# A change to a kernel

A Trainium2 kernel in raw Bass. Each change is traced through the code before it is run; then its result is given, and at the end why.

## The inputs

From the reference program:

~~~python
D_MODEL = 1024
BATCH = 1
SEQ = 256
DEPTH = 2
D_CONV = D_MODEL // 2
D_POOL = D_MODEL // 2
CONV_K = 31
POOL_WINDOWS = (2, 4, 8, 16)
N_POOL_GROUPS = len(POOL_WINDOWS)
POOL_GROUP = D_POOL // N_POOL_GROUPS
POOL_OUT_GROUP = D_MODEL // N_POOL_GROUPS
N_BRANCHES = 2
D_IN = 2 * D_CONV + D_POOL + N_BRANCHES * D_MODEL
N_EXPERT_GROUPS = 4
EXPERTS_PER_GROUP = 8
N_EXPERTS = N_EXPERT_GROUPS * EXPERTS_PER_GROUP
TOP_K = 2
D_EXPERT = D_MODEL // 4
N_MOD = 6
EPS = 1e-6
HEAD_DIM = 64
N_HEADS = D_MODEL // HEAD_DIM
SWA_Q_HEADS = N_HEADS // 2
SWA_KV_HEADS = max(1, SWA_Q_HEADS // 4)
MOBA_HEADS = N_HEADS - SWA_Q_HEADS
SWA_WIDTH = SWA_Q_HEADS * HEAD_DIM
SWA_KV_WIDTH = SWA_KV_HEADS * HEAD_DIM
MOBA_WIDTH = MOBA_HEADS * HEAD_DIM
MIX_WIDTH = SWA_WIDTH + MOBA_WIDTH
IN_COLS = SWA_WIDTH + 2 * SWA_KV_WIDTH + 3 * MOBA_WIDTH
SWA_WINDOW = 128
SWA_BLOCK = 128
MOBA_BLOCK = 256
MOBA_TOPK = 3
MOBA_Q_CHUNK = 128
T5_BUCKETS = 32
T5_MAX_DIST = 128
N_MOD_2 = 9
def setup_inputs(seed=0):
    out = dict(first_inputs(seed))
    for name, value in second_inputs(seed + 1).items():
        if name != "x":
            out[name + "_2"] = value
    return out
def setup_inputs(seed=0):
    import zlib
    import numpy as np
    out = dict(_drawn_inputs(seed))
    spreads = {}
    factors = {'conv_b': 4.547,
     'conv_ln_g': 3.743,
     'conv_ln_b': 7.085,
     'b_conv_out': 5.677,
     'b_router_group': 27.118,
     'b_router_expert': 6.597,
     'mix_b_in_2': 5.396,
     'attn_sinks_2': 4.4,
     'group_gain_2': 7.184,
     'ada_b_2': 2.836}
    for name, (base, spread) in spreads.items():
        noise = np.random.default_rng([zlib.crc32(name.encode()), seed]).standard_normal(out[name].shape)
        drawn = base * np.exp(spread * noise) if base else spread * noise
        out[name] = __import__('jax').numpy.asarray(drawn.astype(out[name].dtype))
    for name, factor in factors.items():
        out[name] = (out[name] * factor).astype(out[name].dtype)
    return out
~~~

## The kernel

This version passes the check below. Parts that the changes do not touch are left out, as marked.

~~~python
import math
from contextlib import ExitStack
import numpy as np
import concourse.bass as bass
from concourse import mybir
F32 = mybir.dt.float32
F32R = mybir.dt.float32r
ALU = mybir.AluOpType
ACT = mybir.ActivationFunctionType
X = mybir.AxisListType.X
P = 128
T = 256
D = 1024
KD = D // P
TH = T // P
# ... lines 16 to 23 left out
GRP = 4
EPG = 8
NE = GRP * EPG
# ... lines 27 to 34 left out
UNITS_FF = 2816 // 256
RING = 4
# ... lines 37 to 39 left out
ARENA = 10560
WINDOWS_MAX = T // P
SLOTS = GRP * P
AHEAD = 3
WIN_1 = [3, 4, 5, 6, 7]
ADA_1 = [None] * AHEAD + [8, 10, 11, 14, 15]
# ... lines 46 to 51 stand in the diff
MIX_2, OUT_2 = [23, 24, 25], [26, 27, 28]
AHEAD_2 = [29, 31, 32]
FFN_2B = [30] + [33 + e for e in range(10)]
UNITS_2 = 40
assert UNITS_1 % RING == 0 and UNITS_2 % RING == 0
# ... lines 57 to 62 stand in the diff
NR_1 = 92
ROWS_2 = dict(ada=(0, 72), pre=(72, 24), post=(96, 24))
NR_2 = 120
ROWS_3 = dict(q=(0, 4), k=(4, 1), qb=(5, 4), kb=(9, 4), gain=(13, 8))
NR_3 = 21
# ... lines 68 to 74 stand in the diff
def build(nc, a, out, scratch):
    with ExitStack() as ctx:
        def sb(name, shape):
# ... lines 78 to 80 left out
        ring = sb("ring", [P, RING, BUF])
        x = sb("x", [P, KD, T])
        arena_at = nc.sbuf_base
        arena = sb("arena", [P, ARENA + 2 * KD * T])
# ... lines 85 to 100 left out
        cvec = sb("cvec", [P, 2 * KD])
# ... lines 102 to 108 left out
        before = sb("before", [P, P])
        ahead = sb("ahead", [P, AHEAD * AC])
        cnext = sb("cnext", [P, KD])
        most = ctx.enter_context(nc.sbuf_tensor("most", [1, 1], mybir.dt.int32))
        cslot = sb("cslot", [P, WINDOWS_MAX, NE])
        stat = sb("stat", [P, 4, 8])
        ps = ctx.enter_context(nc.psum_tensor("ps", [P, 8, 512], F32))
        wsp = nc.alloc_sbuf_tensor_at("wsp", [P, SPLITS, 2, PIECE], F32R, offset=arena_at)
        at = arena_at + 4 * SPLITS * 2 * PIECE
# ... lines 118 to 127 left out
        ga, at = carve(0, KD, T)
        gb, at = carve(at, KD, T)
        vpad, at = carve(at, KC, PAD + T)
        cv, at = carve(at, KC, T)
        sg, at = carve(at, KC, T)
        upad, at = carve(at, KC, UPAD + T)
        w1, at = carve(at, KC, UPAD + T)
        w2, at = carve(at, KC, UPAD + T)
        assert at <= ARENA
        hg, at = carve(0, WINDOWS_MAX, KD * SLOTS)
        hg = hg.rearrange("p w (k s) -> p w k s", k=KD)
        gsel, _ = carve(at, WINDOWS_MAX, TH * SLOTS)
        gsel = gsel.rearrange("p w (h s) -> p w h s", h=TH)
        yg, at = carve(at, WINDOWS_MAX, D)
        gselT, at = carve(at, WINDOWS_MAX, GRP * T)
        gselT = gselT.rearrange("p w (g t) -> p w g t", g=GRP)
        actT, at = carve(at, 2, WINDOWS_MAX * 2 * P)
# ... lines 145 to 150 stand in the diff
        qb, at = carve(at, 4, T)
        kb, at = carve(at, 4, T)
        vb, at = carve(at, TH, 2 * T)
        yT, at = carve(at, KD, T)
        sc, at = carve(at, 4, 384)
        pr, at = carve(at, 4, 384)
        pt, at = carve(at, 2, 384)
        assert at <= ARENA
        landed = [(sem(f"landed{i}"), sem(f"landed_low{i}")) for i in range(RING)]
        free = [(sem(f"free{i}"), sem(f"free_low{i}")) for i in range(RING)]
        small = [sem("small1"), sem("small2")]
        first_in, consts, init_t, init_v, bias_w, bias_r, bias_m, out_s, out_e, fin = (
            sem(n) for n in "first_in consts init_t init_v bias_w bias_r bias_m out_s out_e fin".split())
        arrived, all_in, layer_go = sem("arrived"), sem("all_in"), sem("layer_go")
        cleared = [sem(n) for n in NAMES] + [sem(n) for n in ("act_own", "dve_own", "pool_own", "pe_own")]
        S = Named(**{n: s for n, s in zip(NAMES, cleared)})
        act_own, dve_own, pool_own, pe_own = cleared[-4:]
        block = ctx.enter_context(nc.Block())
        class Own:
# ... lines 170 to 176 left out
            def link(self, ins):
                self(ins)
                self.wait()
        def turn(blk, l, unit):
            return l * ((UNITS_1, UNITS_2)[blk] // RING) + (0, L * UNITS_1 // RING)[blk] + unit // RING
        def wait_landed(eng, blk, l, unit, extra=0, parts=(0, 1)):
            for part in parts:
                eng.wait_ge(landed[unit % RING][part], (turn(blk, l, unit) + extra + 1) * (32, 16)[part])
        def release(eng, unit, parts=(0, 1)):
            for part in parts:
                eng.sem_inc(free[unit % RING][part], 1)
        def units_in(u):
            return u - 1 if u >= AHEAD else 1
        def boundary(eng, own, n, clears=False):
            eng.drain().then_inc(arrived, 1)
            if clears:
                eng.wait_ge(arrived, (n + 1) * 4)
                eng.sem_inc(all_in, 1)
# ... lines 195 to 200 left out
        def w3(unit):
            return ring[:, unit % RING, :].rearrange("p (g k n) -> p g k n", g=3, k=KD)
# ... lines 203 to 210 left out
        def split_part(slot, part, n, view=None):
# ... lines 212 to 219 left out
        def _(sp):
            def acquire(blk, l, unit, extra=0, parts=(0, 1)):
                for part in parts:
                    sp.wait_ge(free[unit % RING][part], turn(blk, l, unit) + extra + 1)
            def send(unit, i, dst, src):
                sp.dma_start(dst, src).then_inc(landed[unit % RING][i // 2], 16)
# ... lines 226 to 231 left out
            def ada_unit(blk, l, w, u, extra=0, col=None):
                unit = (ADA_1, ADA_2)[blk][u]
                acquire(blk, l, unit, extra)
                ada_columns(unit, w, l, slice(u * COLS, (u + 1) * COLS) if col is None else bass.ds(col, COLS))
            def ahead_unit(blk, l, u):
# ... lines 237 to 243 left out
                with sp.Else():
# ... lines 245 to 247 left out
                    else:
                        sp.sem_inc(landed[unit % RING][0], 32)
                        sp.sem_inc(landed[unit % RING][1], 16)
            def group_unit(blk, l, unit, w, groups):
# ... lines 252 to 254 left out
                for g, col in enumerate(groups):
                    cols = slice(col * 256, (col + 1) * 256)
                    last = g == len(groups) - 1
                    parts = ((0, KD),) if not last or len(groups) == 3 else (
# ... lines 259 to 270 left out
            def ffn_unit(l, f, unit, e, extra=0):
                acquire(1, l, unit, extra, (0,))
                for g, w in enumerate((a.ffn_w_gate_2, a.ffn_w_up_2)):
                    send(unit, g, w3(unit)[:, g], w[bass.ds(l, 1), f, :, bass.ds(e * 256, 256)].rearrange(
                        "a (k p) n -> p (a k) n", p=P))
                acquire(1, l, unit, extra, (1,))
                send(unit, 2, wdown(unit), a.ffn_w_down_2[bass.ds(l, 1), f, bass.ds(e * 256, 256), :].rearrange(
                    "a (k p) n -> p (a k) n", p=P))
# ... lines 279 to 289 left out
            with sp.Fori(0, L) as l:
# ... lines 291 to 311 left out
                sp.dma_start(rb[:, 0:GRP], a.b_router_group[lc, :].to_broadcast([P, GRP])).then_inc(small[0], 16)
                sp.dma_start(rb[:, GRP:NL], a.b_router_expert[lc, :].to_broadcast([P, NE])).then_inc(small[0], 16)
# ... lines 314 to 323 left out
                for u in (4, 5):
                    ada_unit(0, l, a.w_ada, u)
                for j in range(2):
                    group_unit(0, l, OUT_1[j], a.w_out, [2 * j, 2 * j + 1])
                for u in (6, 7):
                    ada_unit(0, l, a.w_ada, u)
                with sp.Fori(0, NE // RING - 1) as i:
                    for j in range(RING):
                        expert_unit(0, l, EXPERT_1[j], i * RING + j, i)
                for e in range(NE - RING, NE):
                    if e - (NE - RING) < AHEAD:
# ... lines 335 to 340 stand in the diff
                    sp.dma_start(dst, src).then_inc(small[1], 16)
                kp = "a (k p) -> (a k) p"
                put(stg[0:72, 0, :], a.ada_b_2[lc, :].rearrange(kp, p=P))
# ... lines 344 to 351 left out
                put(stg[13:21, 1, :], a.group_gain_2[lc, :].rearrange(kp, p=P))
                put(vbias[:, 0:P], mb[lc, 640:768].to_broadcast([P, P]))
                put(vbias[:, P:384], mb[lc, 1792:2048].to_broadcast([P, 256]))
# ... lines 355 to 362 stand in the diff
                        ffn_unit(l, 0, FFN_2A[2 + j], i * 4 + 2 + j, i * 2)
                ada_unit(1, l, a.ada_w_2, 11)
                ffn_unit(l, 0, FFN_2A[10], 10)
# ... lines 366 to 371 left out
                ffn_unit(l, 1, FFN_2B[0], 0)
# ... lines 373 to 384 left out
        def _(pe):
            own = Own(pe, pe_own)
            mm = nc.tensor.matmul
# ... lines 388 to 410 left out
            def thrice(dst, slot, n, w, v_hi, v_lo, start, stop):
                hi, lo = (w(split_part(slot, part, n)) for part in range(2))
# ... lines 413 to 415 left out
            def gate_up(at, count, ready=None):
                for q in range(4):
                    pe.wait_ge(S.wlo, count + q + 1)
                    for k in (2 * q, 2 * q + 1):
                        if ready is not None:
                            pe.wait_ge(S.hl, ready + k + 1)
                        for c in range(2):
                            for g in range(2):
                                last = thrice(ps[:, c, g * T:(g + 1) * T], (at + q) % SPLITS, q,
                                              lambda w: w[:, g, k % 2, c * P:(c + 1) * P],
# ... lines 426 to 433 stand in the diff
                    for d in range(KD):
                        last = thrice(ps[:, 4 + d // 2, d % 2 * T:(d % 2 + 1) * T], (at + c) % SPLITS, 4 + c,
                                      lambda w: w[:, d * P:(d + 1) * P],
                                      asp[:, slot, 0, c, :], asp[:, slot, 1, c, :],
                                      start=(first and c == 0 and d % 2 == 0), stop=(final and c == 1))
                    last.then_inc(S.wused, 1)
            def free_after(s, count, unit):
                pe.wait_ge(s, count)
                release(pe, unit)
            def free_behind(count, unit, following, first=False):
                pe.wait_ge(S.down, count)
                release(pe, unit, (0, 1) if first else (1,))
                if following is not None:
                    release(pe, following, (0,))
            def experts(l, nw):
# ... lines 449 to 459 stand in the diff
                                      w3(unit)[:, 0:2, k, :], start=(k == 0), stop=(k == KD - 1))
                    if k1 == KD:
                        last.then_inc(S.gu, 1)
                def turn_act(e):
# ... lines 464 to 466 left out
                    if e % EPG == 0 and e:
                        pe.wait_ge(S.xs, 4 * (e // EPG))
                    for w in range(nw):
# ... lines 470 to 472 left out
                    last.then_inc(S.at_t, 1)
                def down_slots(e):
                    unit = EXPERT_1[e]
                    wait_landed(pe, 0, l, unit, parts=(1,))
                    pe.wait_ge(S.at, e + 1)
                    if e % EPG == 0 and e:
                        pe.wait_ge(S.yg, e // EPG)
                    for w in range(nw):
                        for c in range(2):
                            for n in range(2):
                                last = mm(ps[:, 4 + 2 * w + n, :], actT[:, e % 2, w, c, :],
# ... lines 484 to 490 stand in the diff
                        pe.wait_ge(S.ada_mod, units_in(7) + (g > 0))
                    for p in range(4):
                        if 4 * g + p >= 2:
                            pe.wait_ge(S.xs, 4 * g + p - 1)
                        for c in range(2):
                            for w in range(nw):
                                at = (2 * p + c) * P
                                last = mm(ps[:, 3 - p % 2, c * T:(c + 1) * T], yg[:, w, at:at + P],
                                          gselT[:, w, g, :], start=(w == 0), stop=(w == nw - 1))
                        last.then_inc(S.sc_t, 1)
                up(0, 0, KD)
                for e in range(NE):
                    if e + 1 < NE:
                        up(e + 1, 0, KD // 2)
                    turn_act(e)
                    if e + 1 < NE:
                        up(e + 1, KD // 2, KD)
# ... lines 508 to 515 stand in the diff
            for b in range(3):
                release(pe, b)
            pe.wait_ge(first_in, 16 * 7)
            pe.wait_ge(consts, 4)
            pe.transpose(ps[:, 4, 0:24], stg[0:24, 0, :], ident[0:24, 0:24]).then_inc(init_t, 1)
            for k in range(KD):
                for hf in range(TH):
                    at = k * T + hf * P
                    last = pe.transpose(ps[:, at // 512, at % 512:at % 512 + P],
                                        tA.rearrange("p k t -> p (k t)")[:, hf * D + k * P:hf * D + (k + 1) * P],
# ... lines 526 to 541 left out
            with pe.Fori(0, L) as l:
# ... lines 543 to 548 left out
                for i in range(14):
                    u, g = divmod(i, 3)
                    unit = WIN_1[u]
                    if g != 1:
                        wait_landed(pe, 0, l, unit, parts=(g // 2,))
                    if i == 13:
                        wait_landed(pe, 0, l, unit, parts=(1,))
# ... lines 556 to 642 left out
                mm(ps[:, 4, GRP:2 * GRP], ones[:], og[:, 0, :], start=False, stop=True)
                mm(ps[:, 4, 2 * GRP:3 * GRP], ones[:], og[:, 0, :], start=True, stop=False)
                mm(ps[:, 4, 2 * GRP:3 * GRP], ones[:], og[:, 1, :], start=False, stop=True).then_inc(S.rank, 1)
                def gather(nw):
                    for w in range(nw):
                        for g in range(GRP):
                            for hf in range(TH):
                                last = pe.transpose(ps[:, 6 + g // 2, g % 2 * T + hf * P:g % 2 * T + (hf + 1) * P],
                                                    gsel[:, w, hf, g * P:(g + 1) * P], ident[:])
                        last.then_inc(S.gt_t, 1)
# ... lines 653 to 659 stand in the diff
                            last.then_inc(S.gath_t, 1)
                        pe.wait_ge(S.gt, 2 * w + 2)
                    pe.wait_ge(S.cs_t, 1)
                    for w in range(nw):
                        for g in range(GRP):
                            for hf in range(TH):
                                at = w * NE + g * EPG
                                last = mm(ps[:, 4, at:at + EPG], gsel[:, w, hf, g * P:(g + 1) * P],
# ... lines 668 to 674 stand in the diff
                before_moe = own.n
                with pe.If(fullest > P):
                    gather(2)
                    experts(l, 2)
                after_moe, own.n = own.n, before_moe
                with pe.Else():
                    gather(1)
                    experts(l, 1)
                assert own.n == after_moe
# ... lines 684 to 686 left out
            with pe.Fori(0, L) as l:
# ... lines 688 to 690 left out
                for f in range(2):
                    base, pb = UNITS_FF * f, PIECES_FF * f
                    if f:
                        sum_squares(5)
                        ada_sum(9, 1, 3, 0)
# ... lines 696 to 703 stand in the diff
                    pe.wait_ge(S.prod, base + 1)
                    gate_up(4, pb + 4)
                    dn(0, 8, pb + 8, base + 1, first=True)
# ... lines 707 to 709 left out
                    with pe.Fori(0, 2) as i:
                        for j in range(4):
                            pe.wait_ge(S.prod, i * 4 + base + j + 2)
# ... lines 713 to 717 left out
                    pe.wait_ge(S.prod, base + 10)
# ... lines 719 to 733 left out
                    def pair(bank, unit, g, c0):
# ... lines 735 to 737 left out
                        last.then_inc(S.mm, 1)
                    m0, m1, m2 = MIX_2
                    wait_landed(pe, 1, l, m0)
                    for b in range(2):
# ... lines 742 to 746 left out
                        last.then_inc(S.mm, 1)
# ... lines 748 to 751 left out
                    last.then_inc(S.mm, 1)
                    pe.wait_ge(S.mm, 3)
# ... lines 754 to 760 left out
                    pe.wait_ge(S.mm, 6)
# ... lines 762 to 765 left out
                    for hf in range(TH):
                        evicted(S.qk, 4 + hf)
                        project(ps[:, 3 * (1 - hf), :], lambda k: h[:, k, hf * P:(hf + 1) * P],
                                lambda k: w3(m2)[:, 1:3, k, :]).then_inc(S.mm, 1)
                    pe.wait_ge(S.mm, 9)
# ... lines 771 to 780 left out
                    for i in range(NH + 3):
                        if i < NH:
                            q, k, _ = head(i)
                            if i >= 2:
                                pe.wait_ge(S.sc, i - 1)
                            mm(ps[:, 4 + i % 2, 0:T], q[:, P:T], k, start=True, stop=True)
                            mm(ps[:, 4 + i % 2, T:384], q[:, 0:P], k[:, 0:P], start=True, stop=True).then_inc(S.S, 1)
                        t = i - 2
                        if 0 <= t < NH:
                            pe.wait_ge(S.p, t + 1)
                            if t >= 2:
                                pe.wait_ge(S.pt, t - 1)
# ... lines 793 to 797 left out
                        if t >= 0:
                            _, _, v = head(t)
                            pe.wait_ge(S.pt, t + 1)
# ... lines 801 to 805 left out
                            mm(ps[r:r + HD, bank, P:T], v(1), pt[:, t % 2, T:384], start=False, stop=True
                               ).then_inc(S.pv, 1)
                    sum_squares(3, 2)
                    for k in range(KD):
                        pe.wait_ge(S.yn, k + 1)
                    for c in range(KD):
# ... lines 812 to 814 left out
                        project(ps[:, 4 + c // 2, c % 2 * T:c % 2 * T + T],
                                lambda k: w3(unit)[:, g, k, c % 2 * P:c % 2 * P + P], lambda k: yT[:, k, :]
                                ).then_inc(S.mm, 1)
                        if c in (3, 5, 7):
                            pe.wait_ge(S.mm, 9 + c + 1)
# ... lines 820 to 829 left out
        def _(eng):
            own = Own(eng, act_own)
            act_ = nc.scalar.activation
            def squares(n, src, ready, first, each=1):
                for k in range(KD):
                    if ready is not None:
                        eng.wait_ge(ready, first + k * each)
                    act_(tA[:, k, :], src(k), ACT.Square).then_inc(S.sq, 1)
# ... lines 838 to 841 left out
            def shift(p, at, mods, split=False):
                eng.wait_ge(S.ada_mod, units_in(mods - 1))
                for k in range(KD):
                    eng.wait_ge(S.hn, KD * p + k + 1)
                    act_(hsp[:, 0, k, :] if split else h[:, k, :], h[:, k, :], ACT.Identity,
# ... lines 847 to 849 left out
            def high(at, count, l, unit, n, extra=0):
                if n in (0, 4):
                    wait_landed(eng, 1, l, unit, extra, (n // 4,))
                if not isinstance(count, int) or count >= SPLITS:
# ... lines 854 to 865 stand in the diff
                    eng.wait_ge(S.gt_t, w + 1)
                    for j in range(2):
                        act_(gselT[:, w, 2 * j:2 * j + 2, :], ps[:, 6 + j, :].rearrange("p (g t) -> p g t", g=2),
# ... lines 869 to 894 stand in the diff
            act_(fvec[:], ps[:, 4, 16:24], ACT.Identity).then_inc(init_v, 1)
            eng.wait_ge(bias_w, 1)
            eng.dma_start(scratch, ga.rearrange("p k t -> p (k t)")[0:NH, 0:384]).then_inc(bias_r, 16)
# ... lines 898 to 901 left out
            with eng.Fori(0, L) as l:
# ... lines 903 to 910 left out
                for pair in range(2):
                    eng.wait_ge(S.proj, 5 + pair)
                    eng.wait_ge(S.upad, 1)
                    act_(upad[:, 2 * pair:2 * pair + 2, UPAD:], ps[:, pair, :].rearrange("p (c t) -> p c t", c=2),
                         ACT.Identity).then_inc(S.ev, 1)
                for i in range(6, 14):
# ... lines 917 to 920 left out
                    if i == 10:
                        for c in range(KC):
                            eng.wait_ge(S.lnc, c + 1)
                            act_(sg[:, c, :], cv[:, c, :], ACT.Square).then_inc(S.lnq, 1)
# ... lines 925 to 935 left out
                for j in range(4):
                    eng.wait_ge(S.ht_t, j + 1)
                    act_(tA.rearrange("p k t -> p (k t)")[:, j * 512:(j + 1) * 512], ps[:, j, :], ACT.Identity
                         ).then_inc(S.ht, 1)
                eng.wait_ge(S.log, 1)
                act_(rt[:, 80:88], rt[:, 72:80], ACT.Exp).then_inc(S.lexp, 1)
                eng.wait_ge(S.log, 2)
                act_(rt[:, 90:92], rt[:, 88:90], ACT.Exp).then_inc(S.lexp, 1)
                eng.wait_ge(S.route, 1)
                fullest = eng.value_load(most[0:1, 0:1], min_val=0, max_val=T)
# ... lines 946 to 956 stand in the diff
            root(0)
            boundary(eng, own, L + 1)
            with eng.Fori(0, L) as l:
                squares(0, xk, None, 0)
                root(0)
                for f in range(2):
                    base, pb, units = UNITS_FF * f, PIECES_FF * f, (FFN_2A, FFN_2B)[f]
                    step = 2 - f
                    def hi(at, e, n, i=None):
                        count, extra = (pb + at, 0) if i is None else (i * 24 + pb + at, i * step)
                        high(at, count, l, units[e], n, extra)
                    for n in range(3):
                        hi(n, 0, n)
                    if f:
                        squares(5, xk, S.xp, 9)
                        root(5)
                        shift(2, 48, 12, split=True)
                    else:
                        shift(0, 0, 3, split=True)
# ... lines 976 to 988 stand in the diff
                    hi(12, 2, 2)
                    with eng.Fori(0, 2) as i:
                        for j in range(4):
# ... lines 992 to 1010 stand in the diff
                    if f:
                        continue
                    squares(2, xk, S.xp, 1)
# ... lines 1014 to 1017 left out
                    for n, (dst, c0, bank, name) in enumerate(tiles):
                        eng.wait_ge(S.mm, n + 1)
                        cs = range(1 if name == "k" else 2)
# ... lines 1021 to 1023 left out
                        last.then_inc(S.qk, 1)
                    for i in range(NH + 3):
                        if i < NH:
                            st = stat[:, i % 4, :]
                            eng.wait_ge(S.nm, i + 1)
# ... lines 1029 to 1036 left out
                        if 0 <= t < NH:
                            eng.wait_ge(S.T, t + 1)
                            if t >= 2:
                                eng.wait_ge(S.pv, t - 1)
                            act_(pt[:, t % 2, :], ps[:, 6 + t % 2, 0:384], ACT.Identity).then_inc(S.pt, 1)
                        t = i - 3
                        if t >= 0 and t % 2:
                            eng.wait_ge(S.pv, t + 1)
                            act_(yT[:, t // 2, :], ps[:, t // 2 % 2, 0:T], ACT.Identity).then_inc(S.y, 1)
# ... lines 1046 to 1055 left out
        def _(eng):
            v_ = nc.vector
            own = Own(eng, dve_own)
            def ada_unit(blk, l, unit, n, slot, cond, extra=0, k0=0, k1=KD):
                w = wada(unit)
                if k0 == 0:
                    wait_landed(eng, blk, l, unit, extra)
                    if isinstance(n, int) and n >= 2:
                        eng.wait_ge(S.ada_sum, n - 1)
                for k in range(k0, k1):
                    if k == 0:
                        last = v_.tensor_scalar(acc[:, slot, :], w[:, 0, :], cond[:, 0:1], None, ALU.mult)
                    else:
                        eng.wait_ge(S.ada_part, n * (KD - 1) + k)
                        last = v_.scalar_tensor_tensor(acc[:, slot, :], w[:, k, :], cond[:, k:k + 1],
                                                       acc[:, slot, :], ALU.mult, ALU.add)
                    last.then_inc(S.ada_part if k < KD - 1 else S.ada_acc, 1)
                if k1 == KD:
                    eng.wait_ge(S.ada_acc, n + 1)
                    release(eng, unit)
            def ada_mod(u, bias_at, bank):
                eng.wait_ge(S.ada_sum, u - AHEAD + 1)
# ... lines 1078 to 1082 left out
            def keep_ahead(n, bank):
                eng.wait_ge(S.ada_sum, n)
                v_.tensor_copy(ahead[:], ps[:, bank, 0:AHEAD * AC]).then_inc(S.ada_mod, 1)
# ... lines 1086 to 1094 left out
            def low(at, count, unit, n):
                eng.wait_ge(S.whi, count + 1)
                v_.tensor_tensor(split_part(at % SPLITS, 1, n), piece(unit, n), split_part(at % SPLITS, 0, n, F32),
                                 ALU.subtract).then_inc(S.wlo, 1)
                if n in (3, 5):
                    eng.wait_ge(S.wlo, count + 1)
                    release(eng, unit, (n // 4,))
            def product(slot, count):
                eng.wait_ge(S.sil, count)
                v_.tensor_tensor(silu[:, slot, :, :], silu[:, slot, :, :], ps[:, 0:2, T:2 * T], ALU.mult
                                 ).then_inc(S.prod, 1)
            def low_act(slot, count):
                eng.wait_ge(S.ph, count)
                v_.tensor_tensor(asp[:, slot, 1], silu[:, slot, :, :], asp[:, slot, 0].bitcast(F32), ALU.subtract
                                 ).then_inc(S.act, 1)
            def low_tokens(p, at, n):
                for k in range(KD):
                    eng.wait_ge(S.h, KD * n + k + 1)
                    v_.scalar_tensor_tensor(hsp[:, 1, k, :], h[:, k, :], mod[:, at + k:at + k + 1],
                                            hsp[:, 0, k, :].bitcast(F32), ALU.add, ALU.subtract
                                            ).then_inc(S.hl, 1)
# ... lines 1116 to 1132 left out
            eng.sem_inc(init_v, 1)
# ... lines 1134 to 1141 left out
            with eng.Fori(0, L) as l:
                def ada1(u):
                    ada_unit(0, l, ADA_1[u], u - AHEAD, (u - AHEAD) % 2, cvec)
# ... lines 1145 to 1227 left out
                slot = rt[:, 280:280 + 2 * WINDOWS_MAX].rearrange("p (w h) -> p w h", h=TH)
# ... lines 1229 to 1247 left out
                v_.tensor_tensor(dg.rearrange("p (h n) -> p h n", h=TH), lg[:, :, 0:GRP], wide(gmax, GRP),
                                 ALU.subtract).then_inc(S.log, 1)
                first_of(og, lg[:, :, 0:GRP], gmax, gmin, cg, GRP)
                eng.sem_inc(S.sel, 1)
# ... lines 1252 to 1277 left out
                v_.tensor_tensor(d2, m2, m1, ALU.subtract).then_inc(S.log, 1)
                first_of(o2, tin, m2, c2, cand, EPG)
                eng.wait_ge(S.lexp, 2)
                own.link(v_.tensor_reduce(gsum, eg.rearrange("p (h n) -> p h n", h=TH), X, ALU.add))
                own.link(v_.scalar_tensor_tensor(wa, e2, 1.0, gsum, ALU.add, ALU.mult))
                own.link(v_.reciprocal(wa, wa))
                own.link(v_.tensor_tensor(wb, wa, e2, ALU.mult))
                for hf in range(TH):
                    own.link(v_.tensor_scalar(cm8[:, hf, :], o1[:, hf, :], wa[:, hf:hf + 1], None, ALU.mult))
                    last = v_.scalar_tensor_tensor(cm8[:, hf, :], o2[:, hf, :], wb[:, hf:hf + 1], cm8[:, hf, :],
                                                   ALU.mult, ALU.add)
                    if hf == 0:
# ... lines 1290 to 1297 stand in the diff
                            eng.wait_ge(S.at_t, e - 1)
                        for w in range(nw):
                            last = v_.scalar_tensor_tensor(act[:, e % 2, w, :], silu[:, e % 2, w, :],
                                                           cslot[:, w, e:e + 1],
# ... lines 1302 to 1319 stand in the diff
                            g = e // EPG - 1
                            for p in range(4):
                                eng.wait_ge(S.sc_t, 4 * g + p + 1)
                                if g:
                                    eng.wait_ge(S.xs, 4 * g + p - 3)
                                for c in range(2):
                                    k = 2 * p + c
                                    last = v_.scalar_tensor_tensor(x[:, k, :], ps[:, 3 - p % 2, c * T:(c + 1) * T],
                                                                   mod[:, 40 + k:41 + k], x[:, k, :],
                                                                   ALU.mult, ALU.add)
# ... lines 1330 to 1335 stand in the diff
                    experts(2)
                after_moe, own.n = own.n, before_moe
                with eng.Else():
                    experts(1)
                assert own.n == after_moe
# ... lines 1341 to 1346 left out
            with eng.Fori(0, L) as l:
                def mod2(n):
                    ada_mod(n, 0, 3)
                def post(n, j, factor, gate_at, ready=None):
# ... lines 1351 to 1354 left out
                    for k in range(KD):
                        v_.scalar_tensor_tensor(h[:, k, :], ps[:, 4 + k // 2, k % 2 * T:k % 2 * T + T],
                                                gs[:, k:k + 1], rstd[:, 0:T], ALU.mult, ALU.mult
                                                ).then_inc(S.post, 1)
# ... lines 1359 to 1361 left out
                for f in range(2):
                    base, pb, units = UNITS_FF * f, PIECES_FF * f, (FFN_2A, FFN_2B)[f]
                    def lo(at, e, n, i=None):
# ... lines 1365 to 1435 left out
                    eng.wait_ge(S.qk, 3)
# ... lines 1437 to 1439 left out
                    last.then_inc(S.vv, 1)
                    for hf in range(TH):
                        eng.wait_ge(S.mm, 8 + hf)
                        v_.tensor_tensor(vb[:, hf, :], ps[:, 3 * (1 - hf), :], vbias[:, P:], ALU.add
                                         ).then_inc(S.vv, 1)
                    for i in range(NH + 1):
                        if i < NH:
# ... lines 1447 to 1451 left out
                            v_.scalar_tensor_tensor(sc[:, i % 4, T:384], bank[:, T:384], HD ** -0.5,
                                                    bias[:, i, P:T], ALU.mult, ALU.add).then_inc(S.sc, 1)
                            eng.wait_ge(S.sc, i + 1)
# ... lines 1455 to 1461 left out
                            last.then_inc(S.nm, 1)
# ... lines 1463 to 1474 left out
                    for k in range(KD):
                        v_.scalar_tensor_tensor(yT[:, k, :], yT[:, k, :], row(vB, ROWS_3, "gain", k),
                                                rstd[:, k // 4 * T:k // 4 * T + T], ALU.mult, ALU.mult
                                                ).then_inc(S.yn, 1)
# ... lines 1479 to 1482 left out
        def _(eng):
# ... lines 1484 to 1502 left out
            with eng.Fori(0, L) as l:
# ... lines 1504 to 1509 left out
                for s in range(KC):
                    dst = (w1, w2)[s % 2]
# ... lines 1512 to 1529 left out
            with eng.Fori(0, L) as l:
                for n in range(3):
                    for k in range(KD):
                        eng.wait_ge(S.post, KD * n + k + 1)
                        g_.tensor_tensor(x[:, k, :], x[:, k, :], h[:, k, :], ALU.add).then_inc(S.xp, 1)
# ... lines 1535 to 1567 left out
~~~

## The check

Each version is built for the chip and then run in the instruction-level simulator with its race detector on. The run must end, and the outputs must be finite and agree with the reference within bounds. A version can fail by a data race, a semaphore race, a deadlock, NaN or inf, wrong values, a read of memory that it has not written, or a refusal by the build. The simulator fills memory that was never written with NaN and refuses most reads of bytes that still belong to an earlier tile.

## Change 1, to the kernel above

~~~diff
--- before.py
+++ after.py
@@ -46,6 +46,8 @@
 BRANCH_1, OUT_1 = 9, [12, 13]
 EXPERT_1 = [16 + e for e in range(28)] + [45, 47, 49, 50]
 AHEAD_1 = [44, 46, 48]
+AHEAD_AT = {26: 0, 28: 1, 29: 2}
+AHEAD_SUM = {28: 0, 29: 1, 31: 2}
 UNITS_1 = 48
 ADA_2 = [None] * AHEAD + [5 + 2 * i for i in range(9)]
 FFN_2A = [3, 4] + [6 + 2 * i for i in range(9)]
@@ -57,6 +59,7 @@
 PIECE = 1024
 SPLITS = 3
 PIECES_FF = 6 * UNITS_FF
+PIECE_1 = 2 * 256
 WIN_GROUPS = [[0, 2, 1], [3, 4, 5], [6, 7, 8], [9, 10, 11], [12, 13]]
 ROWS_1 = dict(norm1=(0, 8), ada=(8, 48), conv_b=(56, 4), ln_g=(60, 4), ln_b=(64, 4), out_b=(68, 8),
               pool_s=(76, 8), norm2=(84, 8))
@@ -68,7 +71,7 @@
 SMALL_1, SMALL_2 = 13, 14
 NAMES = ("vec_t vec ada_acc ada_sum ada_mod sq sum std rstd hn h proj ev v conv ln1 lnc lnq ln2 lnd lnr lnz lns "
          "upad pooled yb_t yb ya_t ya mix o_t xm log_t log ada_part lexp pad ht_t ht sel rank route gath_t gath "
-         "gt_t gt cs_t cs whi wlo wused prod ph hl gu sil act at_t at down yg sc_t xs xe mm qk vv S sc nm e p T pt pv y yn post xp end").split()
+         "gt_t gt cs_t cs gathl whi wlo wused prod ph hl gu sil act at_t at down yg sc_t xs xe mm qk vv S sc nm e p T pt pv y yn post xp end").split()
 class Named(dict):
     def __getattr__(self, name):
         return self[name]
@@ -145,6 +148,14 @@
         actT = actT.rearrange("p s (w c n) -> p s w c n", w=WINDOWS_MAX, c=2)
         assert at <= ARENA + 2 * KD * T
         htok = tA.rearrange("p k t -> p (k t)").rearrange("p (h d) -> p h d", h=TH)
+        hsg = nc.alloc_sbuf_tensor_at("hsg", [P, 2, KD, SLOTS], F32R, offset=arena_at)
+        at_yg = WINDOWS_MAX * KD * SLOTS
+        at_gt = at_yg + WINDOWS_MAX * D
+        at_act = at_gt + WINDOWS_MAX * GRP * T
+        free_at = (at_yg + D, at_gt + GRP * T, at_act + 2 * WINDOWS_MAX * 2 * P)
+        assert ARENA + KD * T <= free_at[2] and free_at[2] + 2 * PIECE_1 <= ARENA + 2 * KD * T
+        wsg = [nc.alloc_sbuf_tensor_at(f"wsg{i}", [P, 2, 2, 256], F32R, offset=arena_at + 4 * v)
+               for i, v in enumerate(free_at)]
         qa, at = carve(0, 4, T)
         ka, at = carve(at, 1, T)
         va, at = carve(at, TH, P)
@@ -335,6 +346,8 @@
                         ahead_unit(0, l, e - (NE - RING))
                     expert_unit(0, l, EXPERT_1[e], e)
             with sp.Fori(0, L) as l:
+                ffn_unit(l, 0, FFN_2A[0], 0)
+                ffn_unit(l, 0, FFN_2A[1], 1)
                 sp.wait_ge(layer_go, l + L + 2)
                 lc = bass.ds(l, 1)
                 def put(dst, src):
@@ -355,8 +368,6 @@
                 put(vbias[:, 384:640], mb[lc, 2048:2304].to_broadcast([P, 256]))
                 put(sinks[:, 0:4], a.attn_sinks_2[lc, 0:4].to_broadcast([P, 4]))
                 put(sinks[:, 4:8], a.attn_sinks_2[lc, 4:8].to_broadcast([P, 4]))
-                ffn_unit(l, 0, FFN_2A[0], 0)
-                ffn_unit(l, 0, FFN_2A[1], 1)
                 with sp.Fori(0, 2) as i:
                     for j in range(4):
                         ada_unit(1, l, a.ada_w_2, 3 + j, i * 2, (i * 4 + 3 + j) * COLS)
@@ -426,8 +437,6 @@
                                               hsp[:, 0, k, :], hsp[:, 1, k, :],
                                               start=(k == 0 and g == 0), stop=(k == KD - 1))
                     last.then_inc(S.wused, 1)
-                pe.wait_ge(S.wused, count + 4)
-                pe.sem_inc(S.gu, 1)
             def down(at, count, slot, first, final):
                 for c in range(2):
                     pe.wait_ge(S.wlo, count + c + 1)
@@ -449,11 +458,22 @@
                 def up(e, k0, k1):
                     unit = EXPERT_1[e]
                     if k0 == 0:
-                        wait_landed(pe, 0, l, unit, parts=(0,))
+                        if nw == 2:
+                            wait_landed(pe, 0, l, unit, parts=(0,))
                         need = e - 1 if nw == 1 else e
                         if need > 0:
                             pe.wait_ge(S.act, need)
                     g = e // EPG
+                    if nw == 1:
+                        for k in range(k0, k1):
+                            n = KD * e + k
+                            w, dst = wsg[n % SPLITS], ps[:, e % 2, :]
+                            hi, lo = (hsg[:, part, k, g * P:(g + 1) * P] for part in range(2))
+                            pe.wait_ge(S.wlo, n + 1)
+                            mm(dst, hi, w[:, 0], start=(k == 0), stop=False)
+                            mm(dst, lo, w[:, 0], start=False, stop=False)
+                            mm(dst, hi, w[:, 1], start=False, stop=(k == KD - 1)).then_inc(S.wused, 1)
+                        return
                     for k in range(k0, k1):
                         for w in range(nw):
                             last = mm(ps[:, e % 2 if nw == 1 else w, :], hg[:, w, k, g * P:(g + 1) * P],
@@ -484,7 +504,11 @@
                                           wdown(unit)[:, c, n * 512:(n + 1) * 512],
                                           start=(e % EPG == 0 and c == 0), stop=(e % EPG == EPG - 1 and c == 1))
                     last.then_inc(S.down, 1)
-                    free_behind(e + 1, unit, EXPERT_1[e + 1] if e + 1 < NE else None, e == 0)
+                    if nw == 1:
+                        pe.wait_ge(S.down, e + 1)
+                        release(pe, unit, (1,))
+                    else:
+                        free_behind(e + 1, unit, EXPERT_1[e + 1] if e + 1 < NE else None, e == 0)
                 def scatter(g):
                     pe.wait_ge(S.yg, g + 1)
                     if g == 0 or g == GRP - 1:
@@ -508,8 +532,8 @@
                     down_slots(e)
                     if e == 1:
                         ada_sum(7 - AHEAD, (7 - AHEAD) % 2, 3)
-                    u = e - (NE - AHEAD)
-                    if u >= 0:
+                    if e in AHEAD_SUM:
+                        u = AHEAD_SUM[e]
                         ada_sum(8 - AHEAD + u, (8 - AHEAD + u) % 2, 3, u * AC)
                     if e % EPG == EPG - 1:
                         scatter(e // EPG)
@@ -653,7 +677,7 @@
                         for k in range(KD):
                             n = w * KD + k
                             if n >= 4:
-                                pe.wait_ge(S.gath, n - 3)
+                                pe.wait_ge(S.gathl if nw == 1 else S.gath, n - 3)
                             for hf in range(TH):
                                 last = mm(ps[:, k % 4, :], htok[:, hf, k * P:(k + 1) * P], gsel[:, w, hf, :],
                                           start=(hf == 0), stop=(hf == TH - 1))
@@ -668,7 +692,7 @@
                                           rt[:, 184 + hf * EPG:184 + (hf + 1) * EPG], start=(hf == 0),
                                           stop=(hf == TH - 1))
                     last.then_inc(S.cs, 1)
-                    pe.wait_ge(S.gath, KD * nw)
+                    pe.wait_ge(S.gathl if nw == 1 else S.gath, KD * nw)
                 pe.wait_ge(S.ht, 4)
                 pe.wait_ge(S.route, 1)
                 fullest = pe.value_load(most[0:1, 0:1], min_val=0, max_val=T)
@@ -696,8 +720,6 @@
                     def dn(e, at, count, done, first=False, final=False):
                         pe.wait_ge(S.act, done)
                         down(at, count, (base + e) % 2, first, final)
-                        pe.wait_ge(S.wused, count + 2)
-                        pe.sem_inc(S.down, 1)
                     if f:
                         pe.wait_ge(S.prod, base)
                     gate_up(0, pb, KD * f)
@@ -854,12 +876,12 @@
                     eng.wait_ge(S.wused, count - SPLITS + 1)
                 act_(split_part(at % SPLITS, 0, n), piece(unit, n), ACT.Identity).then_inc(S.whi, 1)
             def gate_silu(slot, count):
-                eng.wait_ge(S.gu, count)
+                eng.wait_ge(S.wused, count)
                 act_(silu[:, slot, :, :], ps[:, 0:2, 0:T], ACT.Silu).then_inc(S.sil, 1)
-            def high_act(slot, count):
+            def high_act(slot, count, pieces=None):
                 eng.wait_ge(S.prod, count)
-                if not isinstance(count, int) or count >= 3:
-                    eng.wait_ge(S.down, count - 2)
+                if pieces is not None:
+                    eng.wait_ge(S.wused, pieces)
                 act_(asp[:, slot, 0], silu[:, slot, :, :], ACT.Identity).then_inc(S.ph, 1)
             def gather(nw):
                 for w in range(nw):
@@ -869,26 +891,43 @@
                              ACT.Identity).then_inc(S.gt, 1)
                     for k in range(KD):
                         eng.wait_ge(S.gath_t, w * KD + k + 1)
-                        act_(hg[:, w, k, :], ps[:, k % 4, :], ACT.Identity).then_inc(S.gath, 1)
-            def experts(nw):
+                        act_(hsg[:, 0, k, :] if nw == 1 else hg[:, w, k, :], ps[:, k % 4, :], ACT.Identity
+                             ).then_inc(S.gath, 1)
+            def experts(l, nw):
                 def silu_slots(e):
-                    eng.wait_ge(S.gu, e + 1)
+                    if nw == 1:
+                        eng.wait_ge(S.wused, KD * (e + 1))
+                    else:
+                        eng.wait_ge(S.gu, e + 1)
                     for w in range(nw):
                         last = act_(silu[:, e % 2, w, :], ps[:, e % 2 if nw == 1 else w, 0:256], ACT.Silu)
                     last.then_inc(S.sil, 1)
-                silu_slots(0)
+                def high_parts(n0, n1):
+                    for n in range(n0, min(n1, KD * NE) if nw == 1 else n0):
+                        e, k = divmod(n, KD)
+                        if k == 0:
+                            wait_landed(eng, 0, l, EXPERT_1[e], parts=(0,))
+                        if n >= SPLITS:
+                            eng.wait_ge(S.wused, n - SPLITS + 1)
+                        act_(wsg[n % SPLITS][:, 0], w3(EXPERT_1[e])[:, 0:2, k, :], ACT.Identity).then_inc(S.whi, 1)
+                def results(e):
+                    eng.wait_ge(S.down, e + 1)
+                    for w in range(nw):
+                        last = act_(yg[:, w, :].rearrange("p (n m) -> p n m", n=2), ps[:, 4 + 2 * w:6 + 2 * w, :],
+                                    ACT.Identity)
+                    last.then_inc(S.yg, 1)
+                high_parts(0, KD + 2)
                 for e in range(NE):
+                    silu_slots(e)
+                    high_parts(KD * e + 10, KD * e + 11)
+                    if e and e % EPG == 0:
+                        results(e - 1)
+                    high_parts(KD * e + 11, KD * e + 15)
                     eng.wait_ge(S.at_t, e + 1)
                     act_(actT[:, e % 2, 0:nw], ps[:, 2, 0:nw * 256].rearrange("p (w c n) -> p w c n", w=nw, c=2),
                          ACT.Identity).then_inc(S.at, 1)
-                    if e + 1 < NE:
-                        silu_slots(e + 1)
-                    if e % EPG == EPG - 1:
-                        eng.wait_ge(S.down, e + 1)
-                        for w in range(nw):
-                            last = act_(yg[:, w, :].rearrange("p (n m) -> p n m", n=2), ps[:, 4 + 2 * w:6 + 2 * w, :],
-                                        ACT.Identity)
-                        last.then_inc(S.yg, 1)
+                    high_parts(KD * e + 15, KD * e + 18)
+                results(NE - 1)
             eng.wait_ge(init_t, 1)
             act_(cvec[:], ps[:, 4, 0:16], ACT.Silu).then_inc(init_v, 1)
             eng.wait_ge(init_v, 1)
@@ -946,11 +985,11 @@
                 before_moe = own.n
                 with eng.If(fullest > P):
                     gather(2)
-                    experts(2)
+                    experts(l, 2)
                 after_moe, own.n = own.n, before_moe
                 with eng.Else():
                     gather(1)
-                    experts(1)
+                    experts(l, 1)
                 assert own.n == after_moe
                 boundary(eng, own, l + 1)
             squares(0, xk, None, 0)
@@ -976,13 +1015,13 @@
                     hi(3, 0, 3)
                     hi(4, 1, 0)
                     hi(5, 1, 1)
-                    gate_silu(base % 2, base + 1)
+                    gate_silu(base % 2, pb + 4)
                     hi(6, 1, 2)
                     high_act(base % 2, base + 1)
                     hi(7, 1, 3)
                     hi(8, 0, 4)
                     hi(9, 0, 5)
-                    gate_silu((base + 1) % 2, base + 2)
+                    gate_silu((base + 1) % 2, pb + 8)
                     hi(10, 2, 0)
                     high_act((base + 1) % 2, base + 2)
                     hi(11, 2, 1)
@@ -992,19 +1031,19 @@
                             hi(13 + 6 * j, 2 + j, 3, i)
                             hi(14 + 6 * j, 1 + j, 4, i)
                             hi(15 + 6 * j, 1 + j, 5, i)
-                            gate_silu((base + j) % 2, i * 4 + base + 3 + j)
+                            gate_silu((base + j) % 2, i * 24 + pb + 14 + 6 * j)
                             hi(16 + 6 * j, 3 + j, 0, i)
-                            high_act((base + j) % 2, i * 4 + base + 3 + j)
+                            high_act((base + j) % 2, i * 4 + base + 3 + j, i * 24 + pb + 10 + 6 * j)
                             hi(17 + 6 * j, 3 + j, 1, i)
                             hi(18 + 6 * j, 3 + j, 2, i)
                     hi(61, 10, 3)
                     hi(62, 9, 4)
                     hi(63, 9, 5)
-                    gate_silu((base + 10) % 2, base + 11)
+                    gate_silu((base + 10) % 2, pb + 62)
                     hi(64, 10, 4)
-                    high_act((base + 10) % 2, base + 11)
+                    high_act((base + 10) % 2, base + 11, pb + 58)
                     hi(65, 10, 5)
-                    eng.wait_ge(S.down, UNITS_FF * (f + 1))
+                    eng.wait_ge(S.wused, pb + PIECES_FF)
                     n = 6 * f + (1 - f)
                     squares(n, lambda k: ps[:, 4 + k // 2, k % 2 * T:k % 2 * T + T], None, 0)
                     root(n)
@@ -1290,8 +1329,26 @@
                         own(last)
                 last.then_inc(S.cs_t, 1)
                 def experts(nw):
-                    eng.wait_ge(S.cs, 1)
-                    own.link(v_.tensor_copy(cslot[:, 0:nw, :], ps[:, 4, 0:nw * NE].rearrange("p (w n) -> p w n", w=nw)))
+                    def low_parts(n0, n1, ada=None):
+                        steps = iter(range(0, KD, 2))
+                        for n in range(n0, min(n1, KD * NE) if nw == 1 else n0):
+                            e, k = divmod(n, KD)
+                            v, w = w3(EXPERT_1[e])[:, 0:2, k, :], wsg[n % SPLITS]
+                            eng.wait_ge(S.whi, n + 1)
+                            v_.tensor_tensor(w[:, 1], v, w[:, 0].bitcast(F32), ALU.subtract).then_inc(S.wlo, 1)
+                            if k == KD - 1:
+                                eng.wait_ge(S.wlo, n + 1)
+                                release(eng, EXPERT_1[e], (0,))
+                            for k in steps if ada is not None else ():
+                                ada(k, k + 2)
+                                break
+                        for k in steps if ada is not None else ():
+                            ada(k, k + 2)
+                    if nw == 1:
+                        for k in range(KD):
+                            eng.wait_ge(S.gath, k + 1)
+                            v_.tensor_tensor(hsg[:, 1, k, :], ps[:, k % 4, :], hsg[:, 0, k, :].bitcast(F32),
+                                             ALU.subtract).then_inc(S.gathl, 1)
                     def weigh(e):
                         eng.wait_ge(S.sil, e + 1)
                         if e >= 2:
@@ -1302,18 +1359,23 @@
                                                            ps[:, e % 2 if nw == 1 else w, 256:512],
                                                            ALU.mult, ALU.mult)
                         last.then_inc(S.act, 1)
+                    eng.wait_ge(S.cs, 1)
+                    own.link(v_.tensor_copy(cslot[:, 0:nw, :], ps[:, 4, 0:nw * NE].rearrange("p (w n) -> p w n", w=nw)))
+                    low_parts(0, KD + 2)
                     for e in range(NE + 1):
+                        ada = None
                         if e < NE:
                             weigh(e)
+                            low_parts(KD * e + 10, KD * e + 11)
                         if e == 0:
-                            ada1(7)
+                            def ada(k0, k1):
+                                ada_unit(0, l, ADA_1[7], 7 - AHEAD, (7 - AHEAD) % 2, cvec, 0, k0, k1)
                         elif e == 2:
                             ada_mod(7, ROWS_1["ada"][0], 3)
                             eng.wait_ge(S.ada_mod, units_in(7))
-                        u = e - (NE - RING)
-                        if 0 <= u < AHEAD:
-                            n = 8 - AHEAD + u
-                            ada_unit(0, l, AHEAD_1[u], n, n % 2, cnext)
+                        elif e in AHEAD_AT:
+                            def ada(k0, k1, u=AHEAD_AT[e], n=8 - AHEAD + AHEAD_AT[e]):
+                                ada_unit(0, l, AHEAD_1[u], n, n % 2, cnext, 0, k0, k1)
                         elif e == NE:
                             keep_ahead(8, 3)
                         if e and e % EPG == 0:
@@ -1330,6 +1392,8 @@
                                     if c == 0:
                                         own(last)
                                 last.then_inc(S.xs, 1)
+                        if e < NE:
+                            low_parts(KD * e + 11, KD * e + 18, ada)
                 fullest = eng.value_load(most[0:1, 0:1], min_val=0, max_val=T)
                 before_moe = own.n
                 with eng.If(fullest > P):
~~~

### Trace

1. Hunks in order.
 - Constants: `AHEAD_AT`, `AHEAD_SUM`, `PIECE_1 = 512`, semaphore `gathl`.
 - Layout: `hsg` over `hg`, and three `wsg` buffers inside the arena.
 - SP: `ffn_unit` for `FFN_2A[0]` and `[1]` goes ahead of the `layer_go` wait.
 - PE: the `gu` and `down` increments leave the second block. One-window `up` becomes three F32R products per k. Part 0 is no longer released by PE when `nw == 1`. Ahead sums run at e = 28, 29, 31. The gather waits on `gathl`.
 - ACT: `gate_silu` and `high_act` wait on `wused`. `high_parts` and `results` are new.
 - DVE: `low_parts`, the `gathl` loop, and ada units in steps of two k.

2. Layout in words. `at_yg` = 2·8·512 = 8192, `at_gt` = 8192+2048 = 10240, `at_act` = 12288.
 - wsg0 is 9216–10240, wsg1 11264–12288, wsg2 13312–14336.
 - The assert reads 10560+2048 = 12608 ≤ 13312 and 14336 ≤ 14656, so it holds. `PIECE_1*2` = 1024 equals 2·2·256.
 - wsg0 lies on `yg[:,1]` and `gsel[:,1]`, wsg1 on `gselT[:,1]`, and wsg2 follows `actT`, which ends at 13312. With `nw == 1`, only index 0 of these is used.

3. Does ACT overwrite something still being read? `gather(1)` on ACT waits `S.gath_t` up to 8, so every matmul reading `htok` has finished before `high_parts(0, 10)`. The later `cs` matmuls read `gsel[:, 0]`, words 8192–9216, outside wsg0. The writers of `gsel[:,1]` are left out. The two-window gather reads it behind `S.route` with no printed wait of its own, and ACT also waits `S.route`. The lower half `hsg[:,1]`, words 4096–8192, is written by DVE after `gath`.

4. Gather banks. PE fills bank k%4, ACT reads it and increments `gath`, then DVE waits `gath` k+1, reads the bank and increments `gathl`. PE's n = 4 waits `gathl` ≥ 1 before refilling bank 0. ACT on k+1 and DVE on k are in different banks, so no collision in the Trainium skill's PSUM sense arises. DVE enters this loop before waiting `cs`, and PE's `cs` work waits only on `gt` and `cs_t`, already given. No cycle.

5. Operands: `hsg` and `wsg` are F32R on both matmul sides. The DVE subtraction takes one PSUM input (`ps`) and one SBUF input; the other subtraction has no PSUM input. The start flag is set only at k == 0 on the first of three products, so the bank's bits are cleared once. Dropping lo·lo is the same scheme as `thrice`.

6. Weight ring of three, first trips. ACT n = 3 waits `wused` 1; n = 9 waits 7, supplied by `up(0, 0, 8)`. `silu_slots(0)` waits 8. n = 10 waits 8. PE `up(1,0,4)` is n = 8..11 and needs `wlo` 12: DVE does 10 and 11 after `weigh(0)`, and ACT n = 11 needs `wused` 9. ACT n = 14 needs 12, met before `turn_act(0)`. Then ACT waits `at_t` 1. Next n = 15, 16, 17 need 13, 14, 15, which `up(1,4,8)` supplies, and its n = 15 needs only ACT's n = 15. `silu_slots(1)` then waits 16. It advances.

7. Reuse of a slot: ACT n+3 waits `wused` n+1, and PE incremented that after waiting `wlo` n+1. So both the DVE read of `w[:,0]` and the PE reads precede the rewrite; DVE's write of `w[:,1]` follows through `whi`. The silu slot: `wused` 8(e+1) implies PE passed `act` ≥ e-1, so `weigh(e-2)` is done. Bank e%2 is covered by the same wait.

8. Middle trip e = 8. PE has done `up(8)` then `down(7)`, and waits `yg` 1 in `scatter(0)`. ACT: `silu_slots(8)` waits 72, met; n = 74 waits 72; `results(7)` waits `down` 8, met. DVE: `weigh(8)`, n = 74, then `sc_t` and `xs`, which lets the scatter finish. ACT n = 75 needs `wused` 73, given after the scatter by `up(9)`, whose n = 72 is already split. No cycle.

9. Can the ring starve near the end? SP order is 44, 45 (e28), 46, 47 (e29), 48, 49 (e30), 50 (e31).
 - DVE at e = 26 needs 44, which needs `down(24)`: earlier.
 - ACT n = 232 at the end of e = 27 needs 47 behind 46, which needs `down(26)`. PE gets there on `at` 27, already given.
 - n = 240 at the end of e = 28 needs 49 behind 48, which needs 44, released at DVE's e = 26.
 - n = 248 at e = 29 needs 50, hence 46, released at DVE's e = 28, and 45's part 1 after `down(28)`.
 - n = 7 at DVE's e = 29 waits `ada_sum` 6, which PE gives after `down(28)`. That needs `at` 29, part 1 of unit 45 and, ahead of it, `up(29, KD // 2, KD)`, whose pieces DVE has already split.
 
 `AHEAD_SUM` waits for `ada_acc` 6, 7, 8, all from earlier DVE trips. `keep_ahead(8, 3)` then has its 8.

10. Bank 3 for the ahead sums: scatter(2) output was drained by `xs` 12, waited at `turn_act(24)`; scatter(3) waits `ada_mod` with `(g > 0)`, so `keep_ahead` reads first. Slot n%2 of `acc` at n = 7 is protected by the `ada_sum` 6 wait.

11. Inner `for k in steps` shadows k in `low_parts`. The test `k == KD - 1` runs before it, and `divmod` resets k next trip. Four steps cover k 0–8; for `nw == 2` the range is empty and the trailing loop runs all four. At e = 31 the ranges begin at 258 against a cap of 256, empty.

12. Release counts: for `nw == 1` part 0 comes once per expert from DVE after `wlo`, part 1 once from PE. ACT waits landed part 0 and DVE follows `whi`. For `nw == 2` `free_behind` is unchanged and `low_parts` releases nothing.

13. Second block counts. Pieces: gate_up 0 ends at 4, gate_up 1 at 8, down 0 at 10, gate_up 2 at 14, down 1 at 16. `gate_silu` at 4, 8, 14+6j matches; `high_act` for unit 2+j waits 10+6j, down of unit j. Last: 62, 58, then 66 = `PIECES_FF`. For f = 1 the first two `high_act` have no `wused` wait. Is `asp` still being read? ACT passed `wused` at `pb + PIECES_FF` at the end of f = 0, which closes it. Any hidden wait on `S.down` or `S.gu` is left out; printed DVE helpers wait `sil`, `ph` and `whi`.

14. SP move: unit 3 needs slot 3's previous unit (47, later 39) and unit 4 needs slot 0's (48, later 40) free. These releases are in the previous layer and do not depend on the small loads. `landed` counts are absolute, and `acquire` holds an early load until the slot's previous unit is released, so it meets no older wait. Semaphores `whi`, `wlo`, `wused`, now also used in block one, are in `NAMES` and cleared at the boundary after drains.

15. No fault is found. The riskiest access is ACT's write of `wsg[2]` inside the gathered-token area, closed by `eng.wait_ge(S.gath_t, w * KD + k + 1)`. Remaining doubt lies with lines left out. The forecast is that the version passes.

Verdict before the run: it passes the check (chance of passing: 82 in 100).

### Result

The version passed the check.

## Why change 1 passed

A near version deadlocked:

~~~text
DeadlockException: Deadlock detected!
simulate(): machine quiescent with 34 timeline(s) still parked — deadlock:
  core 0 I-11395: parked on SemWait { wait: SyncWait { sync_type: semaphore, id: 180, ant_name: Some("whi"), wait_mode: sem_ge_imm, wait_value: Some(241), wait_reg: None }, receive_overhead_ns: 7 }
  core 0 I-12745: parked on SemWait { wait: SyncWait { sync_type: semaphore, id: 130, ant_name: Some("layer_go"), wait_mode: sem_ge_reg, wait_value: None, wait_reg: Some("Pool_tmp_12742") }, receive_overhead_ns: 8 }
[cut]
~~~

From that version to this one (the hunks that bear on the fault; one other is left out):

~~~diff
--- before.py
+++ after.py
@@ -47,4 +47,6 @@
 EXPERT_1 = [16 + e for e in range(28)] + [45, 47, 49, 50]
 AHEAD_1 = [44, 46, 48]
+AHEAD_AT = {26: 0, 28: 1, 29: 2}
+AHEAD_SUM = {28: 0, 29: 1, 31: 2}
 UNITS_1 = 48
 ADA_2 = [None] * AHEAD + [5 + 2 * i for i in range(9)]
@@ -531,6 +533,6 @@
                     if e == 1:
                         ada_sum(7 - AHEAD, (7 - AHEAD) % 2, 3)
-                    u = e - (NE - AHEAD)
-                    if u >= 0:
+                    if e in AHEAD_SUM:
+                        u = AHEAD_SUM[e]
                         ada_sum(8 - AHEAD + u, (8 - AHEAD + u) % 2, 3, u * AC)
                     if e % EPG == EPG - 1:
@@ -1329,5 +1331,5 @@
                 def experts(nw):
                     def low_parts(n0, n1, ada=None):
-                        steps = iter(range(KD))
+                        steps = iter(range(0, KD, 2))
                         for n in range(n0, min(n1, KD * NE) if nw == 1 else n0):
                             e, k = divmod(n, KD)
@@ -1338,10 +1340,9 @@
                                 eng.wait_ge(S.wlo, n + 1)
                                 release(eng, EXPERT_1[e], (0,))
-                            if ada is not None:
-                                k = next(steps)
-                                ada(k, k + 1)
-                        if ada is not None:
-                            for k in steps:
-                                ada(k, k + 1)
+                            for k in steps if ada is not None else ():
+                                ada(k, k + 2)
+                                break
+                        for k in steps if ada is not None else ():
+                            ada(k, k + 2)
                     if nw == 1:
                         for k in range(KD):
@@ -1374,6 +1374,6 @@
                             ada_mod(7, ROWS_1["ada"][0], 3)
                             eng.wait_ge(S.ada_mod, units_in(7))
-                        elif 0 <= u < AHEAD:
-                            def ada(k0, k1, u=u, n=8 - AHEAD + u):
+                        elif e in AHEAD_AT:
+                            def ada(k0, k1, u=AHEAD_AT[e], n=8 - AHEAD + AHEAD_AT[e]):
                                 ada_unit(0, l, AHEAD_1[u], n, n % 2, cnext, 0, k0, k1)
                         elif e == NE:
~~~

The tightest place is the weight ring near the last experts. SP's queue there runs 44, 45, 46, 47, 48, 49, 50. Unit 49 holds expert 30 and sits behind 48, and 48 reuses the slot of 44. So 44 must be released before ACT and DVE need piece n = 240.

In the near version the ada work on 44 ran in DVE's trip e = 28, one k after each piece of `low_parts(235, 242)`. After n = 235 to 239 only five of eight steps were done. DVE then waited for `whi` 241, the value in the message. That increment needs unit 49, which needs 48, which needs the release of 44 that DVE had yet to make. The message names only the wait; the cycle comes from the code. The Pool wait on `layer_go` is likely downstream.

`AHEAD_AT = {26: 0, 28: 1, 29: 2}` releases 44 after n = 222 in trip 26. `range(0, KD, 2)` finishes 46 after n = 238 and 48 after n = 246, before pieces 240 and 248. `AHEAD_SUM` puts the first sum at e = 28. Left at e = 29, it would wait on `up(30, KD // 2, KD)` while DVE waits for `ada_sum` 6 after n = 243 (not run).

On a chip. No chip run of this version is shown, and a pass in the simulator leaves that open.

The trace in hindsight. The forecast was right. Step 9 decided it: "n = 240 at the end of e = 28 needs 49 behind 48, which needs 44, released at DVE's e = 26" is the chain that the near version closes into a cycle. Recounted, 44 waits for `down(24)`, 46 for `down(26)`, and 50 for 46.

Step 9 did not place each release among the pieces of its own trip; with step 11's four steps they fall after n = 222, 238 and 246. Step 15 ranked a `wsg[2]` write as riskiest rather than the ring; its "inside the gathered-token area" rests on the left-out placement of `tA`. Steps 3, 13 and 14 also leaned on left-out lines, and the pass settles those doubts for the simulator only.

To carry over. When a change makes an engine interleave a ring unit's work with waits for later pieces, list the loader's queue order and check that the unit's release comes before the first wait for a piece queued behind that slot's reuse. Check the accumulator's sum wait in the same way.
